# A change to a kernel

A Trainium2 kernel in Tile. Each change is traced through the code before it is run; then its result is given, and at the end why.

## The inputs

From the reference program:

~~~python
D_MODEL = 1024
BATCH = 1
SEQ = 256
DEPTH = 2
GRID_W = 64
CTX_LEN = 256
HEAD_DIM = 64
N_HEADS_A = 8
N_KV_A = 2
N_HEADS_B = 8
N_KV_B = 2
G_A = N_HEADS_A // N_KV_A
G_B = N_HEADS_B // N_KV_B
QA = N_HEADS_A * HEAD_DIM
KVA = N_KV_A * HEAD_DIM
QB = N_HEADS_B * HEAD_DIM
KVB = N_KV_B * HEAD_DIM
IN_PROJ_WIDTH = QA + 2 * KVA + QB + 2 * KVB
IN_SPLITS = (QA, QA + KVA, QA + 2 * KVA, QA + 2 * KVA + QB, QA + 2 * KVA + QB + KVB)
MIX_OUT_WIDTH = QA + QB
WINDOW = 128
Q_BLOCK = 128
ROPE_THETA = 10000.0
ATTN_SCALE = HEAD_DIM ** -0.5
CONV_WIDTH = 3
D_FF = 2816
N_EXPERTS = 8
TOP_K = 2
D_FF_EXPERT = 3584
N_ADA = 6
EPS = 1e-6
N_ATTN_LAYERS = (DEPTH + 1) // 2
N_CONV_LAYERS = DEPTH // 2
kernel_name = 'hybrid_dit_gqa_window_shortconv_moe'
_drawn_inputs = setup_inputs
def setup_inputs(seed: int = 0) -> dict:
    key = jax.random.key(seed)
    ks = jax.random.split(key, 25)
    f32 = jnp.float32
    D = D_MODEL
    NE, NO = N_ATTN_LAYERS, N_CONV_LAYERS
    def nrm(k, shape, scale):
        return jax.random.normal(k, shape, f32) * scale
    return {
        'x': nrm(ks[0], (BATCH, SEQ, D), 1.0),
        'c': nrm(ks[1], (BATCH, D), 1.0),
        'ctx': nrm(ks[2], (BATCH, CTX_LEN, D), 1.0),
        'c_ctx': nrm(ks[3], (D,), 1.0),
        'ada_w': nrm(ks[4], (DEPTH, D, N_ADA * D), 0.5 * D ** -0.5),
        'ada_b': nrm(ks[5], (DEPTH, N_ADA * D), 0.01),
        'norm1_g': 1.0 + nrm(ks[6], (DEPTH, D), 0.05),
        'norm2_g': 1.0 + nrm(ks[7], (DEPTH, D), 0.05),
        'attn_w_in': nrm(ks[8], (NE, D, IN_PROJ_WIDTH), D ** -0.5),
        'attn_w_out': nrm(ks[9], (NE, MIX_OUT_WIDTH, D), MIX_OUT_WIDTH ** -0.5),
        'qnorm_a': 1.0 + nrm(ks[10], (NE, HEAD_DIM), 0.05),
        'knorm_a': 1.0 + nrm(ks[11], (NE, HEAD_DIM), 0.05),
        'qnorm_b': 1.0 + nrm(ks[12], (NE, HEAD_DIM), 0.05),
        'knorm_b': 1.0 + nrm(ks[13], (NE, HEAD_DIM), 0.05),
        'sink_b': nrm(ks[14], (NE, N_HEADS_B), 0.5),
        'ffn_w_gate': nrm(ks[15], (NE, D, D_FF), D ** -0.5),
        'ffn_w_up': nrm(ks[16], (NE, D, D_FF), D ** -0.5),
        'ffn_w_down': nrm(ks[17], (NE, D_FF, D), D_FF ** -0.5),
        'conv_w_in': nrm(ks[18], (NO, D, 3 * D), D ** -0.5),
        'conv_w': nrm(ks[19], (NO, CONV_WIDTH, D), CONV_WIDTH ** -0.5),
        'conv_w_out': nrm(ks[20], (NO, D, D), D ** -0.5),
        'router_w': nrm(ks[21], (NO, D, N_EXPERTS), D ** -0.5),
        'moe_w_gate': nrm(ks[22], (NO, N_EXPERTS, D, D_FF_EXPERT), D ** -0.5),
        'moe_w_up': nrm(ks[23], (NO, N_EXPERTS, D, D_FF_EXPERT), D ** -0.5),
        'moe_w_down': nrm(ks[24], (NO, N_EXPERTS, D_FF_EXPERT, D), D_FF_EXPERT ** -0.5),
    }
def setup_inputs(seed=0):
    import zlib
    import numpy as np
    out = dict(_drawn_inputs(seed))
    spreads = {}
    factors = {'qnorm_a': 8.0, 'knorm_a': 8.0, 'qnorm_b': 8.0, 'knorm_b': 8.0, 'sink_b': 8.0}
    for name, (base, spread) in spreads.items():
        noise = np.random.default_rng([zlib.crc32(name.encode()), seed]).standard_normal(out[name].shape)
        drawn = base * np.exp(spread * noise) if base else spread * noise
        out[name] = jnp.asarray(drawn.astype(out[name].dtype))
    for name, factor in factors.items():
        out[name] = (out[name] * factor).astype(out[name].dtype)
    return out
~~~

## The kernel

This version passes the check below. Parts that the changes do not touch are left out, as marked.

~~~python
from contextlib import ExitStack
import numpy as np
import concourse.bass as bass
import concourse.tile as tile
from concourse import mybir
F32 = mybir.dt.float32
F32R = mybir.dt.float32r
I32 = mybir.dt.int32
AF = mybir.ActivationFunctionType
OP = mybir.AluOpType
AX = mybir.AxisListType
D = 1024
KD = D // 128
S = 256
NT = S // 128
# ... lines 16 to 18 left out
NG = 2816 // 256
EPS = 1e-6
NEG = -1e30
V_C, V_CC, V_N1, V_N2, V_AB, V_CW, V_R = 0, 1, (2, 4), (3, 5), (6, 12), 18, 21
C_TRI, C_M0, C_M1, C_IO, C_COS, C_SIN, C_NSIN, C_LT8, C_END = (0, 128, 256, 384, 512, 576, 640, 704, 768)
def trunk(ctx, tc, i, out, dbg=None):
    nc = tc.nc
    pe, act, dve, sp = nc.tensor, nc.scalar, nc.vector, nc.sync
    dbg = dbg or {}
    def pool(name, bufs, space=None, side="left"):
        kw = {"space": space} if space else {"side": side}
        return tc.tile_pool(name=name, bufs=bufs, reuse_waits="tile", **kw)
    PS = bass.MemoryType.PSUM
    const = ctx.enter_context(pool("const", 1))
    small = ctx.enter_context(pool("small", 2))
    raw1 = ctx.enter_context(pool("raw1", 5))
    cur = {}
    def acc():
        return cur["acc"].tile([128, 512], F32, name="acc")
    def pm():
        return cur["pm"].tile([128, 512], F32, name="pm")
    def dump(name, ap):
        if name in dbg:
            sp.dma_start(dbg[name], ap)
    ring = [raw1] * 5
    def load(src, n=2048):
        ring.append(ring.pop(0))
        t = ring[-1].tile([128, 2048], F32, name="raw")
        sp.dma_start(t[:, :n], src)
        return t
    def parts(r, p):
        hi = p.tile([128, 1024], F32R, name="hi")
        lo = p.tile([128, 1024], F32R, name="lo")
        act.activation(hi, r, AF.Copy)
        dve.tensor_sub(lo, r, hi.bitcast(F32))
        return hi, lo
    order = [i["w_out"][u] for u in range(4)]
    for g in range(NG + 1):
        order += [i["ffn_g"][g], i["ffn_u"][g]] if g < NG else []
        order += [i["ffn_d"][g - 1]] if g else []
    for j in range(5):
        order += [i["conv_i"][j, n] for n in (1, 2, 0)] if j < 4 else []
        order += [i["conv_o"][j - 1]] if j else []
    chunks = [(e, c) for e in range(NE) for c in range(NFC)]
    for n in range(len(chunks) + 1):
        if n < len(chunks):
            order += [i[m][(*chunks[n], h)] for h in range(2) for m in ("moe_g", "moe_u")]
# ... lines 66 to 76 stand in the diff
                    at[1] = extra.pop(u)()
# ... lines 78 to 85 stand in the diff
        used[0] += 1
        return ready.pop(used[0] - 1)
    vec = const.tile([128, 29, 8], F32, name="vec")
    cid = const.tile([128, 130], F32, name="cid")
    cst = const.tile([128, C_END], F32, name="cst")
    x = const.tile([128, NT, D], F32, name="x")
    ident, sel = cid[:, 0:128], cid[:, 128:130]
    iota = cst[:, C_IO:C_IO + 128]
    epsd = const.tile([128, 1], F32, name="epsd")
    eps64 = const.tile([128, 1], F32, name="eps64")
    one = const.tile([128, 1], F32, name="one")
    spad = const.tile([128, KD, 32], F32, name="spad")
    ada = [const.tile([128, 6, KD, 2], F32, name=f"ada{l}") for l in range(2)]
    amod = {(l, n): const.tile([128, KD, 2], F32, name=f"amod{l}{n}") for l in range(2) for n in range(2)}
    def modulate(l, n, ks=slice(0, KD)):
        w = ks.stop - ks.start
        g = vec[:, (V_N1 if n == 0 else V_N2)[l], ks]
        r = 1 if l else 2
        dve.scalar_tensor_tensor(amod[l, n][:, ks, 0:r], ada[l][:, 3 * n + 1, ks, 0:r], 1.0,
                                 g[:, :, None].to_broadcast([128, w, r]), op0=OP.add, op1=OP.mult)
    pending = [(8 + 4 * (w - 2) + j, 0, w, j) for w in range(2, 6) for j in range(4)]
    pending += [(24 + 4 * w + j, 1, w, j) for w in range(6) for j in range(4)]
    def ada_sum(raw, ps):
        raw = raw.rearrange("p (k c) -> p k c", k=KD)
        for h in range(2):
            for q in range(4):
                kk = h * 4 + q
                pe.matmul(ps[q * 32:(q + 1) * 32, 0:256], spad[:, kk, :], raw[:, kk, :],
                          start=(h == 0), stop=(h == 1), tile_position=(0, q * 32))
    def ada_copy(ps):
        sb = small.tile([128, 256], F32, name="adasb")
        act.copy(sb, ps[:, 0:256])
        return sb
    def ada_turn(ps, sb):
        for m in range(2):
            pe.matmul(ps[:, 2 * m:2 * m + 2], sb[:, m * 128:(m + 1) * 128], sel, start=True, stop=True)
    def ada_add(ps, l, ws, k0):
        if len(ws) == 2:
            dst, bias = ada[l][:, ws[0]:ws[1] + 1, k0, :], vec[:, V_AB[l] + ws[0]:V_AB[l] + ws[1] + 1, k0]
        else:
            dst, bias = ada[l][:, ws[0], k0:k0 + 2, :], vec[:, V_AB[l] + ws[0], k0:k0 + 2]
        dve.tensor_add(dst, ps[:, 0:4].rearrange("p (m r) -> p m r", m=2), bias[:, :, None].to_broadcast([128, 2, 2]))
    class Unit:
        def __init__(self, n=0):
            self.idx, self.l, self.w, self.j = pending.pop(n)
            self.raw = load(i["ada_w"][self.idx])
        def sum(self, ps):
            self.ps = ps
            ada_sum(self.raw, ps)
# ... lines 135 to 146 left out
    def ada_vector():
        idx, l, w, j = pending.pop(0)
        raw = load(i["ada_w"][idx]).rearrange("p (k c) -> p k c", k=KD)
# ... lines 150 to 152 left out
        dve.tensor_scalar(a, raw[:, 0], spad[:, 0, 0:1], None, op0=OP.mult)
        for k in range(1, KD):
            dve.scalar_tensor_tensor(a, raw[:, k], spad[:, k, 0:1], a, op0=OP.mult, op1=OP.add)
# ... lines 156 to 165 left out
    def gate_rows(l, w, hs=(0, 1), g=None):
        g = g or cur["gate"].tile([128, D], F32, name="g")
# ... lines 168 to 181 left out
    def mac(ps, hh, hl, wh, wl, first, last):
        for j, p in enumerate(ps):
            pe.matmul(p, hh, wh[j], start=first, stop=False)
        for j, p in enumerate(ps):
            pe.matmul(p, hh, wl[j], start=False, stop=False)
        for j, p in enumerate(ps):
            pe.matmul(p, hl, wh[j], start=False, stop=last)
    manual = ExitStack()
    manual.enter_context(tc.manual_schedule())
    actx = ExitStack()
    att = actx.enter_context(pool("att", 1, side="right"))
    pX = ExitStack()
    xT = pX.enter_context(pool("xt", 1)).tile([128, KD, 512], F32, name="xT")
# ... lines 195 to 201 left out
    pH, pA, pA2, pP = ExitStack(), ExitStack(), ExitStack(), ExitStack()
    pa = pA.enter_context(pool("pa", 1, side="right"))
    hk = pH.enter_context(pool("hk", 1, side="right"))
    pa2 = pA2.enter_context(pool("pa2", 2))
    cur["acc"] = pP.enter_context(pool("accA", 6, PS))
    cur["pm"] = pP.enter_context(pool("pmA", 2, PS))
    hh = pa.tile([128, KD, S], F32R, name="hh")
    hl = pa.tile([128, KD, S], F32R, name="hl")
# ... lines 210 to 213 left out
    def fetch(s, t):
        if s:
            r = pa2.tile([128, D], F32, name="xh")
            sp.dma_start(r, i["ctx"][t * 128:(t + 1) * 128, :])
# ... lines 218 to 237 left out
    def modulated(k, s):
        c = slice(s * 256, (s + 1) * 256)
        full = pa2.tile([128, 256], F32, name="full")
# ... lines 241 to 246 left out
        dve.tensor_scalar(full, xT[:, k, c], a, b, op0=OP.mult, op1=OP.add)
        dve.tensor_sub(dl, full, dh.bitcast(F32))
        return dh, dl
    def w_in_parts(k, raw):
        kvh, kvl = (pa2.tile([128, 512], F32R, name=n, bufs=4) for n in ("kvh", "kvl"))
        act.activation(kvh, raw[:, 1024:1536], AF.Copy)
        act.activation(qh_[:, k], raw[:, 0:1024], AF.Copy)
        dve.tensor_sub(kvl, raw[:, 1024:1536], kvh.bitcast(F32))
        dve.tensor_sub(ql_[:, k], raw[:, 0:1024], qh_[:, k].bitcast(F32))
# ... lines 256 to 353 left out
    pA2.close()
    def rope(dst, src, t, g, n, tmp):
        t1 = T1[:, t, g].rearrange("p g e c -> p g (e c)")
        dve.tensor_mul(dst, src, t1[:, :, None, :].to_broadcast([128, *n, 64]))
        for e in range(2):
            dve.tensor_mul(tmp[:, :, :, e * 32:(e + 1) * 32], src[:, :, :, (1 - e) * 32:(2 - e) * 32],
                           T2[:, t, g, e][:, :, None, :].to_broadcast([128, *n, 32]))
        dve.tensor_add(dst, dst, tmp)
    pB = ExitStack()
    pb = pB.enter_context(pool("pb", 1))
# ... lines 364 to 368 left out
    class Keys:
# ... lines 370 to 382 left out
        def heads(self):
            dve.reciprocal(self.ss, self.ss)
            kn = hk.tile([128, 2, 4, 64], F32, name="kn")
            tmp = hk.tile([128, 4, 64], F32, name="kt")
# ... lines 387 to 390 left out
            for m in range(2):
# ... lines 392 to 394 left out
                else:
                    rope(two(self.sq[:, m]), two(kn[:, m]), m, slice(2, 4), [2, 2], two(tmp))
# ... lines 397 to 401 left out
        def turn(self, m, banks):
            kc = 2 - 2 * self.s + m
            for e, dst in enumerate((kTh, kTl)):
# ... lines 405 to 409 left out
    def query_squares(srcs, t, g0=0):
        for g, src in enumerate(srcs, g0):
# ... lines 412 to 418 left out
    class Heads:
        def __init__(self, src, t, g):
# ... lines 421 to 423 left out
            self.tmp = pb.tile([128, 8, 64], F32, name="qj")
            self.qs = pb.tile([128, 8, 2, 64], F32R, name="qs")
        def half(self, e):
            dve.tensor_mul(self.tmp[:, :, e * 32:(e + 1) * 32], self.src[:, :, (1 - e) * 32:(2 - e) * 32],
# ... lines 428 to 432 left out
        def add(self):
            self.half(1)
            dve.tensor_add(self.qr, self.qr, self.tmp)
# ... lines 436 to 486 left out
    pH.close()
    pA.close()
    pP.close()
    pP, pC, pD = ExitStack(), ExitStack(), ExitStack()
    ot = actx.enter_context(pool("ot", 1, side="right"))
    oTh, oTl = (ot.tile([128, KD, S], F32R, name=n) for n in ("oTh", "oTl"))
    cur["early"] = pD.enter_context(pool("early", 4, side="right"))
    pb2 = pC.enter_context(pool("pb2", 4, side="right"))
    qT[1] = pB.enter_context(pool("pb3", 1)).tile([128, 16, 128], F32R, name="qT1")
    cur["acc"] = ctx.enter_context(pool("acc", 4, PS))
    ptp = pP.enter_context(pool("pt", 2, PS))
    oop = pP.enter_context(pool("oo", 1, PS))
    cur["pm"] = pP.enter_context(pool("ad", 1, PS))
    mask = pb2.tile([128, NT, 128], F32R, name="mask", bufs=1)
    idr = pb2.tile([128, 128], F32R, name="idr", bufs=1)
    class Pair:
# ... lines 503 to 505 left out
        def scores(self):
            self.banks = [acc() for _ in range(2)]
            t = self.t
            for e, ps in enumerate(self.banks):
# ... lines 510 to 515 left out
        def most(self):
            t, j = self.t, self.j
            self.mx = pb2.tile([128, 2], F32, name="mx")
            for e, ps in enumerate(self.banks):
# ... lines 520 to 526 left out
        def weights(self):
# ... lines 528 to 532 left out
            for e in range(2):
# ... lines 534 to 536 left out
                self.p.append(p)
# ... lines 538 to 570 left out
    def out_step(t, ws, ks):
        c = slice(t * 128, (t + 1) * 128)
        for k in ks:
            mac(mix[t], oTh[:, k, c], oTl[:, k, c], *halves(ws[k]), k == 0, k == KD - 1)
# ... lines 575 to 579 left out
    for n in range(NP + 3):
        if n < NP and n not in (2, 4, 5, 8, 9):
            units.append(Unit())
# ... lines 583 to 587 left out
        if NP - 3 <= n <= NP:
            feed(n - NP + 3)
# ... lines 590 to 594 left out
        if new == n:
            more = Heads(qf[later[n]], *later[n])
            if n:
                more.begin()
        if new is not None and n == new + 1:
            more.add()
        if new is not None and n == new + 2:
            more.low()
        if n == 2:
            pairs[n].scores()
        if 2 <= n < NP + 2:
            pairs[n - 2].turn()
        if n == 1:
            unit.sum(ptp.tile([128, 512], F32, name="pt"))
            unit.copy()
            pairs[n].scores()
            for u in units:
                u.finish()
            units.append(Unit())
            units[2].sum(pm())
            pairs[n].most()
        if 1 <= n <= NP:
            pairs[n - 1].weights()
            pairs[n - 1].normalise()
        if unit and n not in (1, 2):
            unit.sum(pm() if n else ptp.tile([128, 512], F32, name="pt"))
        if n < NP:
            if n not in (1, 2):
                pairs[n].scores()
            if n != 1:
                pairs[n].most()
        if n == 0:
            more.begin()
        if n == 3:
            act.copy(mask.rearrange("p t c -> p (t c)"), cst[:, C_M0:C_M0 + 256])
            act.copy(idr, ident)
        if 2 <= n < NP + 2:
            pairs[n - 2].turned()
        if unit and n != 1:
            unit.copy()
        if n >= 3:
            pairs[n - 3].values()
        if new is not None and n == new + 1:
            more.high()
        if new is not None and n >= new + 2:
            a = n - new - 2
            ps = ptp.tile([128, 512], F32, name="pt")
            more.turn(a, ps)
            stored.append(lambda a=a, ps=ps, h=more: h.store(a, ps, act.copy))
        if unit and n > 1:
            done = [unit]
            unit.turn()
        if n == NP:
            pB.close()
            pX.close()
# ... lines 650 to 657 stand in the diff
            out_step(0, w_out, range(4))
            g1 = gate_rows(0, 2, (0,))
        if n == NP + 1:
            feed(9)
            out_step(0, w_out, range(4, KD))
            gate_rows(0, 2, (1,), g1)
    pairs[-1].finish()
# ... lines 665 to 676 stand in the diff
    def square(tmp, t, h, ss):
        act.activation(tmp, x[:, t, 512 * h:512 * h + 512], AF.Square, accum_out=ss[:, h:h + 1])
    def first_rows(accs, g):
        ss = small.tile([128, 2], F32, name="ss")
        for h in range(2):
            add_rows(accs, g, 0, h, ss)
        return ss
    class Boundary:
        def __init__(self, accs, g, l, n, skip=0):
            self.accs, self.g, self.l, self.n = accs, g, l, n
            self.xs = mp.tile([128, NT, D], F32, name="xhat")
            self.units = [Unit(skip) for _ in range(4)]
        def scale(self, t, st):
            dve.tensor_scalar(self.xs[:, t, 0:512], x[:, t, 0:512], st, None, op0=OP.mult)
            act.activation(self.xs[:, t, 512:1024], x[:, t, 512:1024], AF.Copy, scale=st)
        def flip(self, t, g):
            for k in range(2):
                kk = 2 * g + k
                pe.transpose(self.turn[g][:, k, t * 128:(t + 1) * 128], self.xs[:, t, kk * 128:(kk + 1) * 128], ident)
# ... lines 696 to 702 stand in the diff
            else:
                dve.tensor_scalar(full, ps, a, b, op0=OP.mult, op1=OP.add)
            dve.tensor_sub(tl[:, kk], full, th[:, kk].bitcast(F32))
        def middle(self, ss0, early=False):
            u = self.units
            ss1 = small.tile([128, 2], F32, name="ss")
            st0, st1 = (small.tile([128, 1], F32, name="st") for _ in range(2))
            tmp = None if early else add_half(self.accs, self.g, 1, 0)
            root(st0, ss0)
            self.scale(0, st0)
            tmp = tmp or add_half(self.accs, self.g, 1, 0)
            u[0].sum(acc())
            u[0].copy()
            square(tmp, 1, 0, ss1)
            add_rows(self.accs, self.g, 1, 1, ss1)
            u[1].sum(acc())
            u[1].copy()
            self.turn = [pm().rearrange("p (k c) -> p k c", k=2) for _ in range(4)]
            for g in range(4):
                self.flip(0, g)
            u[0].turn()
            u[2].sum(acc())
            u[1].turn()
            root(st1, ss1)
            self.scale(1, st1)
            u[0].add()
            u[1].add()
            u[2].copy()
        def next(self):
            th = cur["hidden"].tile([128, KD, S], F32R, name="th")
            tl = cur["hidden"].tile([128, KD, S], F32R, name="tl")
            for g in range(4):
                self.flip(1, g)
                self.hidden(2 * g, th, tl)
                self.hidden(2 * g + 1, th, tl)
                if g == 0:
                    self.units[2].turn()
                    self.units[2].add()
            ws = [take(LEAD - n) for n in range(4)]
            ps = [acc()[:, 0:S] for _ in range(4)]
            for k in range(KD):
                c = slice(k * 128, (k + 1) * 128)
                for p, (hi, lo) in zip(ps, ws):
                    pe.matmul(p, hi[:, c], th[:, k], start=(k == 0), stop=False)
                    pe.matmul(p, lo[:, c], th[:, k], start=False, stop=False)
                    pe.matmul(p, hi[:, c], tl[:, k], start=False, stop=(k == KD - 1))
            self.units[3].sum(pm())
            self.units[3].copy()
            return th, tl, ps[0:2], ps[2:4]
    def dense(ps, th, tl):
        for s in range(2):
            hi, lo = take()
            d = ps[:, s * S:(s + 1) * S]
            for k in range(KD):
                c = slice(k * 128, (k + 1) * 128)
                pe.matmul(d, hi[:, c], th[:, k], start=(k == 0), stop=False)
                pe.matmul(d, hi[:, c], tl[:, k], start=False, stop=False)
                pe.matmul(d, lo[:, c], th[:, k], start=False, stop=(k == KD - 1))
    def two(v):
        hi = ph.tile([128, 512], F32R, name="yh")
        lo = ph.tile([128, 512], F32R, name="yl")
        act.copy(hi, v)
        dve.tensor_sub(lo, v, hi.bitcast(F32))
        return hi, lo
    def project(accs, y, first):
        for s in range(2):
            w = halves(take())
            for t in range(NT):
                c = slice(s * S + t * 128, s * S + (t + 1) * 128)
                mac(accs[t], y[0][:, c], y[1][:, c], *w, first and s == 0, False)
    def project_rows(accs, ws, y, t):
        for s in range(2):
            c = slice(s * S + t * 128, s * S + (t + 1) * 128)
            mac(accs[t], y[0][:, c], y[1][:, c], *halves(ws[s]), False, s == 1)
    step = Boundary(mix, g1, 0, 1, 4)
    ss = first_rows(mix, g1)
# ... lines 779 to 790 stand in the diff
    ring[:0] = [raw2] * 3
    ffn = [[acc() for _ in range(2)] for _ in range(NT)]
    prev = None
    def columns(v):
        return [(slice(n * S, (n + 1) * S), p) for n, p in enumerate(v)] if type(v) is list else [(slice(0, 2 * S), v)]
    for g in range(NG):
        if g:
            first = pm(), pm()
            for p in first:
                dense(p, th, tl)
        if g == 1:
            step.units[3].finish()
        if g in (3, 6, 8):
            ada_vector_turn()
        if g == 4:
            gate = gate_rows(0, 5)
        sg = ph.tile([128, 512], F32, name="sg")
        hd = ph.tile([128, 512], F32, name="hd")
        for (c, pg), (_, pu) in zip(*map(columns, first)):
            act.activation(sg[:, c], pg, AF.Silu)
            dve.tensor_mul(hd[:, c], pu, sg[:, c])
        y = two(hd)
        if prev:
            project(ffn, prev, g == 1)
        prev = y
        for _ in range((1, 2, 1, 1, 2, 1, 2, 2, 1, 2, 0)[g]):
            ada_vector()
    act.activation(warm, epsd, AF.Sqrt)
    ws = [take(5), take(4)]
    step = Boundary(ffn, gate, 1, 0, 1)
    project_rows(ffn, ws, prev, 0)
    ss = first_rows(ffn, gate)
    project_rows(ffn, ws, prev, 1)
    step.middle(ss)
    th, tl, *first = step.next()
    dump("x2", x)
    extra[FIRST + 5] = lambda: mp.tile([128, NT, D], F32, name="xhat").rearrange("p t d -> p (t d)")
    am, bm, rw = amod[1, 1], ada[1][:, 3], vec[:, V_R:V_R + 8, :]
    rp = m1.tile([128, KD, NE], F32, name="rp")
    br = m1.tile([128, NE], F32, name="br")
    lg = m1.tile([128, NT, NE], F32, name="lg")
    over = m1.tile([128, 1], I32, name="over")
    tri = m1.tile([128, 128], F32R, name="tri")
    ones = m1.tile([128, 128], F32R, name="ones")
    dve.tensor_copy(tri, cst[:, C_TRI:C_TRI + 128])
    dve.tensor_scalar(ones, cst[:, C_TRI:C_TRI + 128], 0.0, 1.0, op0=OP.mult, op1=OP.add)
    zp = [ph.tile([128, 2, S + 2], F32, name=f"zp{n}", bufs=1) for n in range(2)]
    for z in zp:
        dve.memset(z[:, :, 0:1], 0.0)
        dve.memset(z[:, :, S + 1:S + 2], 0.0)
    mix = [[acc() for _ in range(2)] for _ in range(NT)]
# ... lines 842 to 847 stand in the diff
        pcc, pu = b
        cs = ph.tile([128, 2, S], F32, name="sg")
        z = zp[j % 2]
        for m, ((_, p), (_, u)) in enumerate(zip(columns(pcc), columns(pu))):
            n = m + 1 if j == 0 else 2
            d = cs[:, m:n]
            act.copy(d, p.rearrange("p (k c) -> p k c", c=S))
            dve.tensor_mul(z[:, m:n, 1:S + 1], u.rearrange("p (k c) -> p k c", c=S), d)
        cv = ph.tile([128, 2, S], F32, name="hd")
        for m in range(2):
            k = 2 * j + m
            dve.tensor_scalar(cv[:, m], z[:, m, 0:S], vec[:, V_CW, k:k + 1], None, op0=OP.mult)
            for w in (1, 2):
                dve.scalar_tensor_tensor(cv[:, m], z[:, m, w:w + S], vec[:, V_CW + w, k:k + 1], cv[:, m],
                                         op0=OP.mult, op1=OP.add)
        pb_ = pm()
# ... lines 864 to 876 stand in the diff
            gate = gate_rows(1, 2)
        dve.tensor_mul(cv, pb_.rearrange("p (k c) -> p k c", k=2), cv)
        y = two(cv.rearrange("p k c -> p (k c)"))
        if prev:
            project(mix, prev, j == 1)
        prev = y
        if j == 0:
            step.units[3].finish()
            ada_vector()
        if j in (1, 2):
            ada_vector()
        if j == 2:
            dve.tensor_mul(rp, rw, am[:, :, 0:1].to_broadcast([128, KD, NE]))
            ps = pm()
            for k in range(KD):
                pe.matmul(ps[:, 0:NE], bm[:, k, 0:1].to_broadcast([128, 128]), rw[:, k], start=(k == 0),
# ... lines 893 to 898 stand in the diff
    hT = [ph.tile([128, 2, S], F32, name=n) for n in ("sg", "hd") for _ in range(2)]
    sl = m1.tile([128, NT, NE], F32R, name="sl")
    pos = m1.tile([128, NT, NE], F32, name="pos")
    lt8 = cst[:, C_LT8:C_LT8 + 64].rearrange("p (a b) -> p a b", a=8)
    def flip_rows(t, g, copy):
        c = slice(t * 128, (t + 1) * 128)
        for k in range(2):
            kk = 2 * g + k
            pe.transpose(flat[g][:, k, c], x[:, t, kk * 128:(kk + 1) * 128], ident)
        copy(hT[g][:, :, c], flat[g][:, :, c])
    def logits(t, ks):
        for k in ks:
            pe.matmul(pl[:, t * 8:t * 8 + 8], hT[k // 2][:, k % 2, t * 128:(t + 1) * 128], rp[:, k], start=(k == 0),
                      stop=(k == KD - 1))
    def choose(t):
        dve.scalar_tensor_tensor(lg[:, t], pl[:, t * 8:t * 8 + 8], rs[:, t:t + 1], br, op0=OP.mult, op1=OP.add)
        gt = m1.tile([128, 8, 16], F32, name="gt")
        eq = m1.tile([128, 8, 8], F32, name="eq")
        rank = m1.tile([128, NE], F32, name="rank")
        lj = lg[:, t, None, :].to_broadcast([128, 8, 8])
        li = lg[:, t, :, None].to_broadcast([128, 8, 8])
        dve.tensor_tensor(eq, lj, li, op=OP.is_equal)
        dve.tensor_tensor(gt[:, :, 0:8], lj, li, op=OP.is_gt)
        dve.tensor_mul(gt[:, :, 8:16], eq, lt8)
        dve.reduce_sum(rank, gt, axis=AX.X)
        dve.tensor_scalar(sl[:, t], rank, 1.5, None, op0=OP.is_lt)
    project_rows(mix, ws, prev, 0)
    ss = first_rows(mix, gate)
    project_rows(mix, ws, prev, 1)
    pl = acc()
    root(rs[:, 0:1], ss)
    for g in range(4):
        flip_rows(0, g, act.copy)
    ss = small.tile([128, 2], F32, name="ss")
    units[0].sum(acc())
    add_rows(mix, gate, 1, 0, ss)
    logits(0, range(KD))
    tmp = add_half(mix, gate, 1, 1)
    for g in range(2):
        flip_rows(1, g, act.copy)
    square(tmp, 1, 1, ss)
    choose(0)
    for g in range(2, 4):
        flip_rows(1, g, dve.tensor_copy if g % 2 else act.copy)
    logits(1, range(KD))
    root(rs[:, 1:2], ss)
    units[1].sum(acc())
    choose(1)
    for u in units:
        u.copy()
    slf = sl.rearrange("p t e -> p (t e)")
    pp = acc()
    pe.matmul(pp[:, 0:16], tri, slf, start=True, stop=False)
    pe.matmul(pp[:, 8:16], ones, sl[:, 0], start=False, stop=True)
# ... lines 953 to 960 stand in the diff
        mx = m1.tile([128, NT], F32, name="mx")
        sm = m1.tile([128, NT], F32, name="sm")
        n = pm()
        pe.matmul(n[:, 0:8], ones, sl[:, 0], start=True, stop=False)
        pe.matmul(n[:, 0:8], ones, sl[:, 1], start=False, stop=True)
        dve.reduce_max(mx, lg, axis=AX.X)
        dve.tensor_sub(gts, lg, mx[:, :, None].to_broadcast([128, NT, NE]))
        act.activation(gts, gts, AF.Exp)
        dve.tensor_mul(gts, gts, sl.bitcast(F32))
        dve.reduce_sum(sm, gts, axis=AX.X)
        dve.reciprocal(sm, sm)
        dve.tensor_mul(gts, gts, sm[:, :, None].to_broadcast([128, NT, NE]))
        most = m1.tile([128, 1], F32, name="most")
        dve.reduce_max(most, n[:, 0:8], axis=AX.X)
        dve.tensor_scalar(over, most, 128.5, None, op0=OP.is_gt)
        for u in units:
            u.finish()
        dump("lg", lg)
        dump("gts", gts)
        dump("pos", pos)
    class Expert:
        pass
    def choice(E, e, scaled):
        name, n = ("os", 1) if scaled else ("oh", 2)
        c = me.tile([128, NT, 128], F32, name=name, bufs=n)
        for t in range(NT):
            if scaled:
                dve.tensor_scalar(c[:, t], iota, pos[:, t, e:e + 1], rs[:, t:t + 1], op0=OP.is_equal, op1=OP.mult)
            else:
                dve.tensor_scalar(c[:, t], iota, pos[:, t, e:e + 1], None, op0=OP.is_equal)
        setattr(E, name, c)
    def gather(E, e, ks):
        if ks[0] == 0:
            E.eh = me.tile([128, KD, 128], F32R, name="eh")
            E.el = me.tile([128, KD, 128], F32R, name="el")
        E.ps = pm()
        for k, kk in enumerate(ks):
            for t in range(NT):
                pe.matmul(E.ps[:, k * 128:(k + 1) * 128], x[:, t, kk * 128:(kk + 1) * 128], E.os[:, t],
                          start=(t == 0), stop=(t == NT - 1))
    def modulated_rows(E, ks, name="y", vector=False):
        h = me.tile([128, 512], F32, name=name, bufs=1)[:, 0:128 * len(ks)].rearrange("p (k c) -> p k c", c=128)
        for k, kk in enumerate(ks):
            ps, a, b = E.ps[:, k * 128:(k + 1) * 128], am[:, kk, 0:1], bm[:, kk, 0:1]
            if vector:
                dve.tensor_scalar(h[:, k], ps, a, b, op0=OP.mult, op1=OP.add)
# ... lines 1007 to 1016 left out
    def slots(E, e):
# ... lines 1018 to 1020 left out
        for t in range(NT):
            pe.matmul(E.ps[:, S:S + 1], E.oh[:, t], gts[:, t, e:e + 1], start=(t == 0), stop=(t == NT - 1))
    def slotted(E):
        E.ohT = me.tile([128, S], F32R, name="ohT", bufs=3)
        E.gs = me.tile([128, 1], F32, name="gs")
        act.copy(E.ohT, E.ps[:, 0:S])
        act.copy(E.gs, E.ps[:, S:S + 1])
# ... lines 1028 to 1031 left out
    def turned(C, early=False):
        if early:
            C.dh, C.dl = (cur["y"].tile([128, 512], F32R, name=n) for n in ("yh", "yl"))
# ... lines 1035 to 1039 left out
        sg = me.tile([128, 512], F32, name="sg", bufs=1)
        act.activation(sg, C.g, AF.Silu)
        C.hd = me.tile([128, 512], F32, name="hd", bufs=1)
        dve.tensor_mul(C.hd, C.u, sg)
    def output(E, q):
        if "y" not in cur:
            late.close()
            cur["y"] = ctx.enter_context(pool("ys", 2, side="right"))
        y = me.tile([128, 512], F32, name="y", bufs=1)
        yh = cur["y"].tile([128, 512], F32R, name="yh")
        yl = cur["y"].tile([128, 512], F32R, name="yl")
        dve.scalar_tensor_tensor(y, E.accs[q], E.gs, g2[:, 512 * q:512 * q + 512], op0=OP.mult, op1=OP.mult)
        act.copy(yh, y)
        dve.tensor_sub(yl, y, yh.bitcast(F32))
        E.ys[q] = (yh, yl)
    def scatter(E, q, t):
        E.ps = pm()
        for m, y in enumerate(E.ys[q]):
            pe.matmul(E.ps, E.ohT[:, t * 128:(t + 1) * 128], y, start=(m == 0), stop=(m == 1))
    def scattered(E, q, t):
        c = slice(512 * q, 512 * q + 512)
        if "macc" not in cur:
            cur["macc"] = mp.tile([128, NT, D], F32, name="xhat")
        macc = cur["macc"]
        dve.tensor_add(macc[:, t, c], (x if E is experts[0] else macc)[:, t, c], E.ps)
    hooks = {}
    def hook(n, p, f, *a):
        hooks.setdefault((n, p), []).append((f, a))
    def run(n, p):
        for f, a in hooks.pop((n, p), []):
            f(*a)
    experts = [Expert() for _ in range(NE)]
    for e, E in enumerate(experts):
        E.ys = [None, None]
        n = e * NFC
        if e:
            hook(n - 4, 10, choice, E, e, True)
            for g in range(2):
                ks = range(4 * g, 4 * g + 4)
                hook(n - 3 + g, 2, gather, E, e, ks)
                hook(n - 3 + g, 4, gathered, E, e, ks)
            hook(n - 1, 2, slots, E, e)
            hook(n - 1, 3, slotted, E)
        if e + 1 < NE:
            for q in range(2):
                hook(n + NFC + 1 + q, 0, output, E, q)
            for m in range(4):
# ... lines 1087 to 1092 stand in the diff
        for n in range(2):
            gather(experts[0], 0, ks[n])
            hs.append(modulated_rows(experts[0], ks[n], ("y", "hd", "sg", "y")[g + n], n == 1))
        for n in range(2):
            gathered(experts[0], 0, ks[n], hs[n])
    g2 = cur["gate"].tile([128, D], F32, name="g")
    hook(1, 1, gates)
    hook(3, 2, gate_rows, 1, 5, (0, 1), g2)
    hook(2, 2, slots, experts[0], 0)
    hook(2, 3, slotted, experts[0])
    last, final = None, len(chunks) - 1
    for n in range(len(chunks)):
        e, c = chunks[n]
        E = experts[e]
        if c == 0:
            E.accs = [acc(), acc()]
        C = Expert()
        C.g, C.u = pm(), pm()
        for p in range(8):
            run(n, p)
            if last and p == 3:
                flip(last)
            if last and p == 4:
                turned(last)
            half, m, j = p // 4, (p // 2) % 2, p % 2
            hi, lo = take(4 if n < final else 3)
            for k in range(2):
                f = slice(k * 512, (k + 1) * 512)
                kk = 4 * half + 2 * j + k
                mac([C.u if m else C.g], E.eh[:, kk], E.el[:, kk], [hi[:, f]], [lo[:, f]],
                    kk == 0, kk == KD - 1)
        for p in range(8, 12):
            run(n, p)
            if p == (8 if n == 0 else 9):
                hidden_part(C)
            if last:
                s = p - 8
                w = take(4 if n < final else 2)
                if n == final and s == 3:
                    flip(C)
                    turned(C, True)
                k = slice(s * 128, (s + 1) * 128)
                r = last.c * 4 + s
                mac(last.E.accs, last.dh[:, k], last.dl[:, k], *halves(w), r == 0, r == 4 * NFC - 1)
        C.E, C.c = E, c
        last = C
    ends = {(q, t): pm() for q in range(2) for t in range(NT)}
    macc = cur["macc"]
    w = [halves(take(3)) for _ in range(4)]
    for q, ss in ((0, (0, 1)), (1, (0, 1)), (0, (2, 3)), (1, (2, 3))):
        for s in ss:
            k = slice(s * 128, (s + 1) * 128)
            mac(E.accs[q:q + 1], last.dh[:, k], last.dl[:, k], w[s][0][q:q + 1], w[s][1][q:q + 1], False, s == 3)
    for q in range(2):
        y = me.tile([128, 512], F32, name=("hd", "sg")[q], bufs=1)
        dve.scalar_tensor_tensor(y, E.accs[q], E.gs, g2[:, 512 * q:512 * q + 512], op0=OP.mult, op1=OP.mult)
        for t in range(NT):
            pe.matmul(ends[q, t], E.ohT[:, t * 128:(t + 1) * 128].bitcast(F32), y, start=True, stop=True)
    for q, t in ends:
        c = slice(512 * q, 512 * q + 512)
        dve.tensor_add(macc[:, t, c], macc[:, t, c], ends[q, t])
        sp.dma_start(out[t * 128:(t + 1) * 128, c], macc[:, t, c])
    manual.close()
    flag = nc.values_load(over[0:1, 0:1], min_val=0, max_val=1)
    with tc.If(flag > 0):
        spill(tc, i, out, load, pm, acc, me, m1, x, macc, rs, am, bm, pos, gts, g2, iota, ident)
def spill(tc, i, out, load, pm, acc, me, m1, x, macc, rs, am, bm, pos, gts, g2, iota, ident):
    nc = tc.nc
    pe, act, dve, sp = nc.tensor, nc.scalar, nc.vector, nc.sync
    p2 = m1.tile([128, NT, NE], F32, name="p2")
    dve.tensor_scalar(p2, pos, 128.0, None, op0=OP.subtract)
    for e in range(NE):
        oh = me.tile([128, NT, 128], F32, name="oh")
        os = me.tile([128, NT, 128], F32, name="os", bufs=1)
        for t in range(NT):
            dve.tensor_scalar(oh[:, t], iota, p2[:, t, e:e + 1], None, op0=OP.is_equal)
            dve.tensor_scalar(os[:, t], oh[:, t], rs[:, t:t + 1], None, op0=OP.mult)
        h = me.tile([128, KD, 128], F32, name="eh")
        for g in range(2):
            ps = pm()
            for k in range(4):
                kk = 4 * g + k
                for t in range(NT):
                    pe.matmul(ps[:, k * 128:(k + 1) * 128], x[:, t, kk * 128:(kk + 1) * 128], os[:, t],
                              start=(t == 0), stop=(t == NT - 1))
            for k in range(4):
                kk = 4 * g + k
                dve.tensor_scalar(h[:, kk], ps[:, k * 128:(k + 1) * 128], am[:, kk, 0:1], bm[:, kk, 0:1],
# ... lines 1181 to 1211 left out
        act.copy(ohT[:, 0:S], ps[:, 0:S])
# ... lines 1213 to 1223 left out
def constants():
# ... lines 1225 to 1233 left out
    t = np.arange(S)
# ... lines 1235 to 1245 left out
def layout(x, c, ctx, c_ctx, ada_w, ada_b, norm1_g, norm2_g, attn_w_in, attn_w_out, qnorm_a, knorm_a, qnorm_b,
# ... lines 1247 to 1261 left out
    a["ctx"] = A(np.asarray(ctx)[0])
# ... lines 1263 to 1269 left out
    order = np.concatenate([heads(0, 8), heads(768, 8), heads(512, 2), heads(1280, 2),
                            640 + np.arange(128), 1408 + np.arange(128)])
    a["w_in"] = A(np.asarray(attn_w_in)[0][:, order]).reshape(KD, 128, 1536)
# ... lines 1273 to 1284 left out
def kernel(**inputs):
# ... lines 1286 to 1291 left out
    out = nc.dram_tensor("out_0_dram", (S, D), F32, kind="ExternalOutput").ap()
    with tile.TileContext(nc) as tc, ExitStack() as ctx:
        trunk(ctx, tc, ins, out)
    r = run_bass_kernel_spmd(nc, [arrays], core_ids=[0])
    return r.results[0]["out_0_dram"].reshape(1, S, D)
~~~

## The check

Each version is built for the chip and then run in the instruction-level simulator with its race detector on. The run must end, and the outputs must be finite and agree with the reference within bounds. A version can fail by a data race, a semaphore race, a deadlock, NaN or inf, wrong values, a read of memory that it has not written, or a refusal by the build. The simulator fills memory that was never written with NaN and refuses most reads of bytes that still belong to an earlier tile. Tile gives a tile its slot at its first write; tiles of one tag take their slots in the order in which the code first writes them, while other ready work may be reordered; a deadlock over slots is found when the kernel is built.

## Change 1, to the kernel above

~~~diff
--- before.py
+++ after.py
@@ -66,11 +66,13 @@
         if n:
             order += [i["moe_d"][(*chunks[n - 1], h)] for h in range(2)]
     LEAD = 7
+    second = [n + m for n in (4, *range(12, 95, 8), 99) for m in range(3)]
+    most = [2 * len(order) - 1]
     FIRST = 4 + 3 * NG + 16
     extra = {}
     ready, at, used = {}, [0, None], [0]
     def feed(upto):
-        while at[0] <= min(upto, 2 * len(order) - 1):
+        while at[0] <= min(upto, most[0]):
             u, h = divmod(at[0], 2)
             if h == 0:
                 if u in extra:
@@ -78,8 +80,8 @@
                     sp.dma_start(at[1], order[u])
                 else:
                     at[1] = load(order[u])
-            p = cur["early"] if at[0] < 4 else cur["more"] if at[0] < 2 * FIRST and (2 * FIRST - 1 - at[0]) % 8 < 3 else cur["split"]
-            ready[at[0]] = parts(at[1][:, h * 1024:(h + 1) * 1024], p)
+            p = "early" if at[0] < 4 else "more" if at[0] in second else "split"
+            ready[at[0]] = parts(at[1][:, h * 1024:(h + 1) * 1024], cur[p])
             at[0] += 1
     def take(lead=LEAD):
         feed(used[0] + lead)
@@ -650,8 +652,8 @@
             cur["gate"] = ctx.enter_context(pool("gbc", 1))
             cur["split"] = ctx.enter_context(pool("wsplit", 5))
             mp = ctx.enter_context(pool("mp", 1))
-            mctx = ExitStack()
-            cur["more"] = mctx.enter_context(pool("more", 3))
+            pE = ExitStack()
+            cur["more"] = pE.enter_context(pool("more", 3))
             feed(7)
             mix = [[acc() for _ in range(2)] for _ in range(NT)]
             w_out = [take(0) for _ in range(KD)]
@@ -665,12 +667,14 @@
     pC.close()
     pP.close()
     cur["pm"] = ctx.enter_context(pool("pm", 4, PS))
-    mt = mctx.enter_context(pool("mt", 2))
+    pF = ExitStack()
+    cur["mt"] = pF.enter_context(pool("mt", 2, side="right"))
+    mctx = ExitStack()
     def add_rows(accs, g, t, h, ss):
         square(add_half(accs, g, t, h), t, h, ss)
     def add_half(accs, g, t, h):
         c = slice(512 * h, 512 * h + 512)
-        tmp = mt.tile([128, 512], F32, name="rtmp")
+        tmp = cur["mt"].tile([128, 512], F32, name="rtmp")
         dve.tensor_mul(tmp, accs[t][h], g[:, c])
         dve.tensor_add(x[:, t, c], x[:, t, c], tmp)
         return tmp
@@ -696,7 +700,7 @@
         def hidden(self, kk, th, tl):
             ps = self.turn[kk // 2][:, kk % 2]
             a, b = amod[self.l, self.n][:, kk, 0:1], ada[self.l][:, 3 * self.n, kk, 0:1]
-            full = mt.tile([128, S], F32, name="full")
+            full = cur["mt"].tile([128, S], F32, name="full")
             act.activation(th[:, kk], ps, AF.Identity, scale=a, bias=b)
             if kk % 2:
                 act.activation(full, ps, AF.Identity, scale=a, bias=b)
@@ -779,12 +783,16 @@
     feed(11)
     out_step(1, w_out, range(KD))
     step.middle(ss, True)
+    pF.close()
     pD.close()
     actx.close()
+    pE.close()
+    cur["mt"] = mctx.enter_context(pool("mt2", 2))
     ph = mctx.enter_context(pool("ph", 2))
     raw2 = ctx.enter_context(pool("raw2", 3, side="right"))
     m1 = ctx.enter_context(pool("m1", 1, side="right"))
     late = ExitStack()
+    cur["more"] = late.enter_context(pool("more2", 3, side="right"))
     cur["hidden"] = late.enter_context(pool("hidden", 1, side="right"))
     th, tl, *first = step.next()
     dump("x1", x)
@@ -842,6 +850,8 @@
     prev = None
     for j in range(4):
         b = list(first) if j == 0 else [pm(), pm()]
+        if j == 3:
+            most[0] = 2 * FIRST
         if j:
             for p in b:
                 dense(p, th, tl)
@@ -864,13 +874,15 @@
         dense(pb_, th, tl)
         if j == 3:
             late.close()
+            raw3 = ctx.enter_context(pool("raw3", 3, side="right"))
             raw4 = ctx.enter_context(pool("raw4", 1, side="right"))
             lp = late.enter_context(pool("late", 1, side="right"))
-            def join():
-                ring.append(raw4)
-                return raw4.tile([128, 2048], F32, name="raw")
-            extra[FIRST + 6] = join
-            extra[FIRST + 7] = lambda: lp.tile([128, 2048], F32, name="late")
+            def join(p):
+                ring.append(p)
+                return p.tile([128, 2048], F32, name="raw")
+            for n, p in enumerate((raw3, raw3, raw3, raw4)):
+                extra[FIRST + 6 + n] = lambda p=p: join(p)
+            extra[FIRST + 10] = lambda: lp.tile([128, 2048], F32, name="late")
         if j in (1, 3):
             ada_vector_turn()
         if j == 1:
@@ -893,6 +905,7 @@
                           stop=(k == KD - 1))
             dve.tensor_copy(br, ps[:, 0:NE])
             units = [Unit() for _ in range(2)]
+    most[0] = 2 * FIRST + 2
     ws = [take(5), take(4)]
     rs = const.tile([128, NT], F32, name="rs")
     flat = [pm().rearrange("p (k c) -> p k c", k=2) for _ in range(4)]
@@ -953,8 +966,6 @@
     dve.scalar_tensor_tensor(pos.rearrange("p t e -> p (t e)"), pp[:, 0:16], 1.0, slf.bitcast(F32), op0=OP.add,
                              op1=OP.mult)
     mctx.close()
-    raw3 = ctx.enter_context(pool("raw3", 3))
-    ring += [raw3] * 3
     me = ctx.enter_context(pool("me", 2))
     gts = m1.tile([128, NT, NE], F32, name="gts")
     def gates():
@@ -1087,6 +1098,8 @@
                 hook(n + NFC + 2 + m, 6, scatter, E, m // 2, m % 2)
                 hook(n + NFC + 2 + m, 8, scattered, E, m // 2, m % 2)
     choice(experts[0], 0, True)
+    most[0] = 2 * len(order) - 1
+    feed(2 * FIRST + 2)
     for g in (0, 2):
         ks = [range(2 * g, 2 * g + 2), range(2 * g + 2, 2 * g + 4)]
         hs = []
~~~

### Trace

1. Hunks in order.
   - (a) New list `second` and one-element list `most`.
   - (b) `feed` is capped by `most[0]`.
   - (c) The pool choice in `feed` becomes "early" / "more" / "split" by `second`, for tags `hi` and `lo`.
   - (d) `more` (left, 3 bufs) moves into its own stack `pE`.
   - (e) `mt` becomes `cur["mt"]`, first a right-side pool in `pF`; `mctx` is created empty.
   - (f) `hidden` uses `cur["mt"]`.
   - (g) After the first `middle`: `pF.close()`, `pE.close()`, `mt2` on the left, `more2` on the right inside `late`.
   - (h) At `j == 3` the cap becomes `2 * FIRST`.
   - (i) `raw3` moves to the right side at `j == 3`; `join(p)` is registered for FIRST+6..+9, and `late` for FIRST+10.
   - (j) The cap becomes `2 * FIRST + 2` before `ws`.
   - (k) The old `raw3` and `ring +=` go away.
   - (l) After the first `choice` the cap is lifted and `feed(2 * FIRST + 2)` is called.

2. Numbers. `w_out` is units 0–3, the FFN 33 units (4–36), the conv 16 (37–52); FIRST = 53, so MoE starts at half 106. `second` holds 4–6, 12–14, ..., 92–94, 99–101. The other halves from 7 on go to `split`: 7–11, 15–19, ..., 87–91, 95–98, 102 onward.

3. Does a half reach a pool that is not open? Loop trips up to `n == NP` call `feed(n - NP + 3)`, at most half 3, all "early". `feed(7)` follows the creation of `cur["more"]`, so 4–6 have a pool. `feed(9)` and `feed(11)` add 8–11, all `split`: 7–11 fill its five slots once. Half 12 is first fed by `take(LEAD - n)` in `next()`, with `used` = 8, hence `feed(15)`. `cur["more"]` is already `more2` there. No half lands in the closed pool.

4. Are tiles of `more` read after `pE.close()`? Halves 4–6 are `w_out[4..6]`. Their last reader is `out_step(1, w_out, range(KD))`, traced before the close. `mt2` and `ph` then take those bytes, and Tile orders their first writes behind the readers.

5. Steady state: `take` of half a feeds a+7, and the period is 8 with 3 + 5 slots, so a+7 reuses the slot of a−1.
   - First trip: take 12 feeds 16–19 into the slots of 8–11, whose matmuls `next()` has issued.
   - Middle: take 13 feeds 20 into 12's slot, consumed by `dense` with s = 0.
   - FFN end: `ws` is 72, 73 with leads 5 and 4, both reaching 77, already fed. The next `take(7)` at 74 feeds 79–81 into the slots of 71–73, after `project_rows`.

6. The irregular end: 99–101 reuse the slots of 92–94, a gap of 7 only. At `j == 2`, takes run 88–91 (two `dense`), 92–93 (`pb_`), 94–95 (`project`). Take 92 feeds 99, whose `hi` write on the Scalar engine waits for the matmuls of 92, issued just after it. Does this form a cycle?
   - The matmuls of 92 need parts(92), written at take 85; `th` and `tl`; and a `pm` bank whose earlier readers were traced before.
   - None of that lies behind the write of 99 on the Scalar or Vector queue.
   - So TensorE runs 92, the slot frees, and 99 proceeds. 100 waits on 93 in the same way.
   - 101 waits on 94 in `project`, whose operands are `prev`, the y of `j == 1`, and `mix`.
   - The Trainium skill describes engines as having independent instruction streams joined by semaphores, so a stalled Scalar queue does not hold TensorE. It is a stall, not a cycle.
   - The slot is given at the first write, so tracing the 99 tile before the reader of 92 is not itself an error, unless manual scheduling demands one total order, which the printed lines do not say.

7. Remaining `split` order: 95–98 take the slots of 87–90; 102 takes 91's; 103, 104, 105, 106 take those of 95–98. They are fed at takes 96–99 in `j == 3`: 103 needs 95 (`project`, j = 2), 104 needs 96, 105 needs 97, 106 needs 98. Each is consumed before its take. The cap 106 then stops takes 100–103.

8. Does `late.close()` at `j == 3` close live `more2` tiles? It follows `dense(pb_, ...)`, which consumes 100 and 101; 99 went in the second `dense`. Halves 102–105 are in `split`. `th` and `tl` also have no later reader. Nothing survives the close.

9. At `ws`, the cap 108: take 104 feeds 107 and 108 into the slots of 102 and 103, read in the j = 3 `project`. Half 109 would need 104, still held until `project_rows`, and the cap excludes it. After the cap is lifted, `feed(108)` does nothing since `at[0]` is 109. The first MoE `take(4)` feeds 109 and 110 into the slots of 104 and 105, both done. Half 109 reads `at[1]`, the raw tile of unit 54; no load comes in between.

10. Raw ring: units 53–57 use the eight-entry ring, 58 the `xhat` tile, 59–61 `raw3`, 62 `raw4`, 63 `late`. `join` appends after each, so the ring reaches twelve entries with each pool's slots visited once per turn. The lambda binds `p=p`. Unit 63 belongs to chunk 2, consumed long before `output` closes `late` in chunk NFC + 1 = 8.

11. Stack order. Right: att, ot, early, mt closes mt, early, then ot and att. Then raw2, m1, more2, hidden; closing `late` pops the top two; raw3, raw4, lp follow; later lp goes and ys comes. Left: more is on top when closed, then mt2 and ph, closed by `mctx` before me. Every close is last-in first-out on its side.

12. Space. more2 is 3 × 2 × 4096 = 24576 bytes and hidden 2 × 8192 = 16384: 40960. They are replaced by raw3 24576 + raw4 8192 + lp 8192 = 40960. In the FFN the 24576 bytes only change sides, and after `mctx.close()` raw3 was already counted before. No peak rises.

13. Names. `most` inside `gates` is a local assignment and `Pair.most` is a method, so `feed` still sees the list. The loop `for n, p in enumerate(...)` rebinds trunk-level `n` and `p`, with no later read before reassignment in the printed lines. `tmp` from the right-side `mt` is last used by `square` inside `middle`, before `pF.close()`; `full` is first allocated in `next()`, from `mt2`. A use of bare `mt` in an unprinted line cannot be checked.

14. Weighing: no fault stands. The riskiest access is the write of halves 99–101 into slots whose readers come later in the code; it is closed by `dense(pb_, th, tl)` and `project`, which depend on nothing behind those writes. The forecast is a pass, with a slot deadlock at build as the main remaining risk.

Verdict before the run: it passes the check (chance of passing: 80 in 100).

### Result

The version passed the check.

## Why change 1 passed

A near version deadlocked:

~~~text
DeadlockException: Deadlock detected!
Tile hi_5270 (needed by I-5272, InstActivation from kernel.py::52) is waiting for a slot of tag 'hi' (without tag= or offset=, a tile's tag is its name) of pool 'wsplit' (bufs=4); all of that tag's slots are held by hi_5137, hi_5176, hi_5206, hi_5252.
Tile raw_5661 (needed by I-5662, InstDMACopy from kernel.py::47) is waiting for a slot of tag 'raw' (without tag= or offset=, a tile's tag is its name) of pool 'raw2' (bufs=3); all of that tag's slots are held by raw_5043, raw_5515, raw_5537.
If the tiles on a line above must be live at the same time, raise bufs= for their tag or give some of them another tag.
[cut]
~~~

From that version to this one (the hunks that bear on the fault; 7 others are left out):

~~~diff
--- before.py
+++ after.py
@@ -67,9 +67,11 @@
             order += [i["moe_d"][(*chunks[n - 1], h)] for h in range(2)]
     LEAD = 7
+    second = [n + m for n in (4, *range(12, 95, 8), 99) for m in range(3)]
+    most = [2 * len(order) - 1]
     FIRST = 4 + 3 * NG + 16
     extra = {}
     ready, at, used = {}, [0, None], [0]
     def feed(upto):
-        while at[0] <= min(upto, 2 * len(order) - 1):
+        while at[0] <= min(upto, most[0]):
             u, h = divmod(at[0], 2)
             if h == 0:
@@ -79,6 +81,6 @@
                 else:
                     at[1] = load(order[u])
-            p = cur["early"] if at[0] < 4 else cur["more"] if at[0] < 2 * FIRST and (2 * FIRST - 1 - at[0]) % 8 < 4 else cur["split"]
-            ready[at[0]] = parts(at[1][:, h * 1024:(h + 1) * 1024], p)
+            p = "early" if at[0] < 4 else "more" if at[0] in second else "split"
+            ready[at[0]] = parts(at[1][:, h * 1024:(h + 1) * 1024], cur[p])
             at[0] += 1
     def take(lead=LEAD):
@@ -649,8 +651,8 @@
             pX.close()
             cur["gate"] = ctx.enter_context(pool("gbc", 1))
-            cur["split"] = ctx.enter_context(pool("wsplit", 4))
+            cur["split"] = ctx.enter_context(pool("wsplit", 5))
             mp = ctx.enter_context(pool("mp", 1))
-            mctx = ExitStack()
-            cur["more"] = mctx.enter_context(pool("more", 4))
+            pE = ExitStack()
+            cur["more"] = pE.enter_context(pool("more", 3))
             feed(7)
             mix = [[acc() for _ in range(2)] for _ in range(NT)]
@@ -843,4 +851,6 @@
     for j in range(4):
         b = list(first) if j == 0 else [pm(), pm()]
+        if j == 3:
+            most[0] = 2 * FIRST
         if j:
             for p in b:
@@ -894,5 +906,6 @@
             dve.tensor_copy(br, ps[:, 0:NE])
             units = [Unit() for _ in range(2)]
-    ws = [take(4), take(3)]
+    most[0] = 2 * FIRST + 2
+    ws = [take(5), take(4)]
     rs = const.tile([128, NT], F32, name="rs")
     flat = [pm().rearrange("p (k c) -> p k c", k=2) for _ in range(4)]
@@ -1116,5 +1129,5 @@
                 turned(last)
             half, m, j = p // 4, (p // 2) % 2, p % 2
-            hi, lo = take(3 if n < final else 3)
+            hi, lo = take(4 if n < final else 3)
             for k in range(2):
                 f = slice(k * 512, (k + 1) * 512)
~~~

MoE halves start at `2 * FIRST` = 106, all go to `split`, and none is read before the expert loop. More of them fed early than `split` has slots leaves the Scalar queue waiting for a reader that itself needs later Scalar work (`flip_rows` copies lead through `choose` to the gather).

Here `most[0] = 2 * FIRST` stops takes 100–103 at half 106, and `2 * FIRST + 2` stops the `ws` takes at 108: three halves, in the slots of 98, 102 and 103, whose matmuls depend on none of these writes. The first expert take, with lead 4, reaches 110: five halves in `pool("wsplit", 5)`; 111 reuses 106's slot once 106 is used.

The near version had four slots and no cap, and its `% 8 < 4` put 102–105 in `more`. Halves 106–109 filled `wsplit`. Take 103, with `LEAD = 7`, then asked for 110, which needed 106's slot. The message shows this shape: an activation waiting for `hi` in `wsplit`, four slots held. hi_5270 is likely half 110 and the holders 106–109; the `raw2` line is likely a consequence.

The rule comes from the code and the message. This version without the cap: not run. By the same count, take 103 would then reach 110, five halves in five slots, so the count alone does not show that the cap was needed.

On a chip. No chip run of this version is shown, and a pass in the simulator leaves that open.

The trace in hindsight. The forecast was right. Steps 7 and 9 decided it: 103–106 reuse 95–98, the cap stops takes 100–103, and 107–108 reuse 102–103. Recounted, these hold. Step 14 ranks 99–101 as riskiest; the near run points to MoE halves fed ahead instead, and step 7 never says what its cap prevents. The pass settles step 6's doubt about manual scheduling order and step 13's about a bare `mt` in unprinted lines. Step 10's chunk 8 rests on `NFC`, whose definition is left out.

To carry over. When a prefetch is re-split over pools, count at the phase boundary how many next-phase tiles are fed before that phase's first read. Compare the count with the slots of the pool they land in, since under `manual_schedule` a further tile can wait on a reader that needs work behind it in its own queue.
